# A change to a kernel

A Trainium2 kernel in raw Bass. Each change is traced through the code before it is run; then its result is given, and at the end why.

## The inputs

From the reference program:

~~~python
D_MODEL = 1024
BATCH = 1
SEQ = 1024
DEPTH = 1
CHUNK = 64
PLE_DIM = 256
NORM_EPS = 1e-6
NEG_INF = -1e30
GLA_HEADS = 4
GLA_DK = 128
GLA_DV = 256
GLA_GATE_RANK = 16
GLA_GATE_TEMP = 16.0
SWA_Q_HEADS = 16
SWA_KV_HEADS = 4
SWA_GROUP = SWA_Q_HEADS // SWA_KV_HEADS
SWA_HEAD_DIM = 64
SWA_WINDOW = 128
SWA_WINDOW_CHUNKS = SWA_WINDOW // CHUNK
PEER_HEADS = 8
PEER_NKEYS = 128
PEER_EXPERTS = PEER_NKEYS * PEER_NKEYS
PEER_QDIM = 256
PEER_HALF = PEER_QDIM // 2
PEER_TOPK = 16
PEER_TOKEN_BLOCK = 128
IN_SIZES = (GLA_HEADS * GLA_DK, GLA_HEADS * GLA_DK, GLA_HEADS * GLA_DV, GLA_HEADS * GLA_DV, GLA_GATE_RANK,
            SWA_Q_HEADS * SWA_HEAD_DIM, SWA_KV_HEADS * SWA_HEAD_DIM, SWA_KV_HEADS * SWA_HEAD_DIM)
IN_OFFSETS = tuple(sum(IN_SIZES[:i + 1]) for i in range(len(IN_SIZES) - 1))
IN_WIDTH = sum(IN_SIZES)
kernel_name = 'hybrid_gla_swa_peer_block'
_drawn_inputs = setup_inputs
def setup_inputs(seed: int = 0) -> dict:
    key = jax.random.key(seed)
    ks = jax.random.split(key, 24)
    f32 = jnp.float32
    L = DEPTH
    D = D_MODEL
    def nrm(k, shape, scale):
        return jax.random.normal(k, shape, f32) * scale
    def gain(k, shape):
        return 1.0 + 0.02 * jax.random.normal(k, shape, f32)
    return {
        'x': nrm(ks[0], (BATCH, SEQ, D), 1.0),
        'p': nrm(ks[1], (DEPTH, BATCH, SEQ, PLE_DIM), 1.0),
        'norm_mix': gain(ks[2], (L, D)),
        'w_in': nrm(ks[3], (L, D, IN_WIDTH), D ** -0.5),
        'w_gla_a2': nrm(ks[4], (L, GLA_GATE_RANK, GLA_HEADS * GLA_DK), GLA_GATE_RANK ** -0.5),
        'b_gla_a': 1.0 + nrm(ks[5], (L, GLA_HEADS * GLA_DK), 0.1),
        'gla_onorm': gain(ks[6], (L, GLA_DV)),
        'swa_sinks': nrm(ks[7], (L, SWA_Q_HEADS), 0.5),
        'w_gla_out': nrm(ks[8], (L, GLA_HEADS * GLA_DV, D), (GLA_HEADS * GLA_DV) ** -0.5),
        'w_swa_out': nrm(ks[9], (L, SWA_Q_HEADS * SWA_HEAD_DIM, D), (SWA_Q_HEADS * SWA_HEAD_DIM) ** -0.5),
        'w_branch_gate': nrm(ks[10], (L, D, 2 * D), D ** -0.5),
        'b_branch_gate': nrm(ks[11], (L, 2 * D), 0.02),
        'w_out': nrm(ks[12], (L, D, D), D ** -0.5),
        'norm_ffn': gain(ks[13], (L, D)),
        'peer_wq': nrm(ks[14], (L, D, PEER_HEADS * PEER_QDIM), D ** -0.5),
        'peer_subkeys': nrm(ks[15], (L, 2, PEER_NKEYS, PEER_HALF), PEER_HALF ** -0.5),
        'peer_u': nrm(ks[16], (L, PEER_EXPERTS, D), D ** -0.5),
        'peer_v': nrm(ks[17], (L, PEER_EXPERTS, D), 0.2),
        'norm_ple': gain(ks[18], (L, D)),
        'w_ple_gate': nrm(ks[19], (L, D, D), D ** -0.5),
        'w_ple_proj': nrm(ks[20], (L, PLE_DIM, D), PLE_DIM ** -0.5),
        'norm_final': gain(ks[21], (D,)),
    }
def setup_inputs(seed=0):
    import zlib
    import numpy as np
    out = dict(_drawn_inputs(seed))
    spreads = {}
    factors = {'norm_mix': 3.431,
     'b_gla_a': 2.963,
     'gla_onorm': 16.121,
     'swa_sinks': 64.0,
     'b_branch_gate': 8.0,
     'norm_ffn': 34.016,
     'norm_ple': 64.0,
     'norm_final': 7.544}
    for name, (base, spread) in spreads.items():
        noise = np.random.default_rng([zlib.crc32(name.encode()), seed]).standard_normal(out[name].shape)
        drawn = base * np.exp(spread * noise) if base else spread * noise
        out[name] = __import__('jax').numpy.asarray(drawn.astype(out[name].dtype))
    for name, factor in factors.items():
        out[name] = (out[name] * factor).astype(out[name].dtype)
    return out
~~~

## The kernel

This version passes the check below. Parts that the changes do not touch are left out, as marked.

~~~python
from contextlib import ExitStack
import numpy as np
import concourse.bass as bass
from concourse import mybir
ALU = mybir.AluOpType
ACT = mybir.ActivationFunctionType
AX = mybir.AxisListType
F32 = mybir.dt.float32
U32 = mybir.dt.uint32
P = 128
D = 1024
KT = D // P
SEQ = 1024
NTILE = SEQ // P
CHUNK = 64
EPS = 1e-6
GH, GDK, GDV, GRANK, GTEMP = 4, 128, 256, 16, 16.0
QH, KVH, HD = 16, 4, 64
GROUP = QH // KVH
BAND = 3 * CHUNK
FAR = 1e33
NH, NK, TOPK = 8, 128, 16
NHEAD = NTILE * NH
LOW = -3.0e38
SEGS = (1, 2, 2, 2, 1)
NSEG = len(SEGS)
TT = max(SEGS)
SEG = TT * P
AT = [sum(SEGS[:s]) for s in range(NSEG)]
PW = 256
RS = 3
DS = 3
TK = 11
NS = 10
HB = 2
STEPS = TOPK // 2
ROWS = NHEAD * TOPK
END = NHEAD * STEPS
PER_TILE = NH * STEPS
AHEAD = 2 * STEPS
ODD = tuple(range(1, TOPK, 2))
ON_PE = [(), ODD, ODD, ODD, ODD, ODD, ODD, ODD]
SPARE = 6
IS_PE = [at % TOPK in ON_PE[at // (NH * TOPK)] and at % (NH * TOPK) >= SPARE for at in range(ROWS)]
PE_UPTO, DVE_UPTO = [0], [0]
for _at in range(ROWS):
    PE_UPTO.append(PE_UPTO[-1] + IS_PE[_at])
    DVE_UPTO.append(DVE_UPTO[-1] + (not IS_PE[_at]))
GROUPS = ((0, 1), (2, 3), (4, 5), (6,), (7,))
HOST = {0: 2, 1: 3, 2: 4}
GUEST = {h: q for q, h in HOST.items()}
TAIL = ["T0", "T1", "pg0", "pg1", "pg2", "pg3", "pp", "T2"]
TILES_BY = [sum(len(g) for g in GROUPS[:q]) for q in range(len(GROUPS) + 1)]
def tiles_in(s, n):
    return len(GROUPS[s]) if n in TAIL else SEGS[s]
def front_names(s):
    tt = SEGS[s]
    names = ["nx", "hT0", "hT1", "ga", "gk0", "gk1", "la", "gv0", "gv1", "gv2", "gv3", "gq0", "gq1", "u0",
             "gr0", "gr1", "gr2", "gr3", "o0", "sk", "sv", "t0"]
    names += {1: ["sq0", "sq1", "lg0", "sq2", "ex0", "sq3", "va0", "bgg0", "lg1", "bgg1", "ex1", "glo0", "va1", "bgg2",
                  "glo1", "bgg3", "glo2", "bgs0", "glo3"],
              2: ["sq0", "o1", "sq1", "sq2", "t1", "sq3", "lg0", "bgg0", "ex0", "bgg1", "va0", "glo0", "lg1", "bgg2",
                  "ex1", "glo1", "va1", "bgg3", "lg2", "glo2", "ex2", "bgs0", "va2", "lg3", "glo3", "ex3", "bgs1",
                  "va3"],
              3: ["sq0", "o1", "sq1", "t1", "o2", "sq2", "t2", "lg0", "sq3", "ex0", "bgg0", "va0", "lg1", "bgg1",
                  "ex1", "glo0", "va1", "lg2", "bgg2", "ex2", "glo1", "va2", "lg3", "bgg3", "ex3", "glo2", "va3",
                  "lg4", "bgs0", "ex4", "va4", "lg5", "glo3", "ex5", "bgs1", "va5"]}[tt]
    names += (["bgs1"] if tt == 1 else []) + ["swo0", "bgs2", "swo1", "bgs3", "swo2", "swo3",
                                                     "wo0", "wo1", "wo2", "wo3", "rt", "hb0", "hb1", "wq0", "wq1"]
    if s in GUEST:
        names += ["T0", "wq2", "T1", "wq3", "pg0", "wq4", "pg1", "wq5", "pg2", "wq6", "pg3", "wq7", "pp", "wq8", "T2"]
    else:
        names += [f"wq{j}" for j in range(2, NH + 1)]
    return names
PIECES = ([f"{w}{c}" for w, n in (("gk", 2), ("gv", 4), ("gq", 2), ("gr", 4)) for c in range(n)] + ["sk", "sv"]
          + [f"{w}{c}" for w, n in (("sq", 4), ("bgg", 4), ("glo", 4), ("bgs", 4), ("swo", 4), ("wo", 4), ("wq", NH),
                                    ("pg", 4)) for c in range(n)] + ["pp"])
BEHIND = {"hT0": "nx", "la": "ga", "u0": "la", "o0": "u0", "t0": "o0", "o1": "t0", "t1": "o1", "o2": "t1", "t2": "o2",
          "T1": "T0", "T2": "pp", "wo0": "swo3", "rt": "wo3", "hb0": "rt", "bgg2": "glo0", "bgg3": "glo1",
          "bgs0": "glo2", "bgs1": "glo3", "bgs2": "swo0", "bgs3": "swo1", "swo2": "swo0", "swo3": "swo1",
          "glo2": "glo0", "glo3": "glo1"}
BEHIND.update({f"ex{b}": f"lg{b}" for b in range(2 * TT)})
BEHIND.update({f"va{b}": f"ex{b}" for b in range(2 * TT)})
BEHIND.update({f"lg{b + 1}": f"va{b}" for b in range(2 * TT - 1)})
def plan():
    found = []
    for s in range(NSEG):
        names = [(GUEST[s] if n in TAIL else s, n) for n in front_names(s)]
        last = [n for _, n in names].index("wq1")
        due = PER_TILE * AT[s] - AHEAD - 2
        begin = found[-1][0] + 1 if found else due - last
        at = {}
        for i, (of, n) in enumerate(names):
            step = begin + i * (due - begin) // last if i <= last else due + i - last
            step = max([step, *list(at.values())[-1:], at.get(BEHIND.get(n), step - 1) + 1])
            at[n] = step
            found.append((step, of, n))
    for q, tiles in enumerate(GROUPS):
        if q not in HOST:
            begin = max(found[-1][0] + 1, PER_TILE * (tiles[-1] + 1) + 4)
            found += [(begin + i, q, n) for i, n in enumerate(TAIL)]
    return found
PLAN = plan()
FIRST, LAST = PLAN[0][0], PLAN[-1][0] + 1
STEP_OF = {(s, n): at for at, s, n in PLAN}
AT_STEP = {}
for _at, _s, _n in PLAN:
    AT_STEP.setdefault(_at, []).append((_s, _n))
def feature_banks(tt):
    return [(0, 1)] if 2 * tt * P <= 512 else [(0,), (1,)]
def token_banks(tt):
    return [tuple(range(t, min(t + 2, tt))) for t in range(0, tt, 2)]
def bank_uses(s, n):
    tt = tiles_in(s, n)
# ... lines 115 to 136 left out
def has_vector_part(s, n):
    if n[:2] == "wq":
        return n != "wq0"
    return n in ("nx", "ga", "la", "u0", "o0", "o1", "o2", "T0", "pp", "T2", "wo3", "rt") or (
        n in ("t0", "t1") and int(n[1]) + 1 < SEGS[s]) or n[:2] in ("lg", "ex") or n[:3] in ("glo", "swo")
# ... lines 142 to 146 left out
LOADS = [((s, n), n, USES_END[s, n] - (len(token_banks(SEGS[s])) if n[:2] == "wq" and n != "wq0" else 0))
         for _, s, n in PLAN if n in PIECES]
BATCHES = [sum(2 * t for t in SEGS[:s]) for s in range(NSEG + 1)]
def seg_of(i):
    return max(s for s in range(NSEG) if AT[s] <= i)
class Count:
    def __init__(self):
        self.n = 0
    def next(self):
        self.n += 1
        return self.n
def build(nc, a, out):
    with ExitStack() as ctx:
        def sb(name, shape, dt=F32):
            return ctx.enter_context(nc.sbuf_tensor(name, shape, dt))
        def ps(name, shape):
            return ctx.enter_context(nc.psum_tensor(name, shape, F32))
        def sem(name):
            return ctx.enter_context(nc.semaphore(name))
        def dram(name, shape):
            return nc.dram_tensor(name, shape, F32, kind="Internal").ap()
# ... lines 168 to 191 left out
        def by_feature_tile(b):
            return b[:].rearrange("p (f n) -> p f n", f=KT)
        def by_token_tile(b):
            return b[:].rearrange("p (t n) -> p t n", t=TT)
        hT = by_feature_tile(bufA)
        x1 = by_token_tile(bufA)
        x2 = by_token_tile(bufA)
        gr = by_token_tile(bufB)
        yglT = bufB[:].rearrange("p (t f n) -> p f t n", t=TT, f=KT)
        h2 = by_token_tile(bufB)
# ... lines 202 to 209 left out
        tp = by_token_tile(bufQ)
        HALF = 512 * TT
# ... lines 212 to 226 left out
        junk = bufX[:, 2048:3072]
# ... lines 228 to 233 left out
        stat_h = sb("stat_h", [P, 3, TT])
        stat_t = sb("stat_t", [P, 3, 2 * TT])
# ... lines 236 to 253 left out
        gexp = sb("gexp", [P, 4, TOPK])
        gsum = sb("gsum", [P, 4, 1])
        ginv = sb("ginv", [P, 2, 1])
        dots = sb("dots", [P, 3, TOPK])
# ... lines 258 to 285 left out
        share_step = sem("share_step")
# ... lines 287 to 291 left out
        gelu_done = sem("gelu_done")
        wts_done = sem("wts_done")
# ... lines 294 to 306 left out
        CONST_READY = 16 * len(consts)
        SETUP = 5
# ... lines 309 to 312 left out
        def vector_done(eng, now, s, n):
            assert STEP_OF[s, n] < STEP_OF[now], (now, s, n)
            eng.wait_ge(vec_done, VEC_ORDER[s, n])
        def last_batch(s):
            return 2 * SEGS[s] - 1
        block = ctx.enter_context(nc.Block())
        @block.sync
        def _(sp):
            def tiles(t, s):
                return t[AT[s]:AT[s] + SEGS[s]].rearrange("t p d -> p t d")
            def x_rows(s):
                return x_t[:, AT[s]:AT[s] + SEGS[s], :]
            loaded = Count()
            def weights_for(n):
                while loaded.n < len(LOADS) and STEP_OF[LOADS[loaded.n][0]] <= n:
                    m = loaded.next() - 1
                    _, name, _ = LOADS[m]
                    if m >= RS:
                        sp.wait_ge(bank_full, LOADS[m - RS][2])
                    sp.dma_start(slab[:, m % RS, :], a["slabs"][PIECES.index(name)]).then_inc(slab_in[m % RS], 16)
            def after_stage(at, s, n):
                if at == 1 and n == "bgs3":
                    sp.wait_ge(bank_full, USES_END[s, "bgs3"])
                    sp.dma_start(x1[:, 0:SEGS[s], :], x_rows(s)).then_inc(xres_in, 16)
                if at == 2 and n == "swo3":
                    sp.wait_ge(vec_done, VEC_ORDER[s, "swo3"])
                    sp.dma_start(g_ffn, a["g_ffn"].partition_broadcast(P)).then_inc(gffn_in, 16)
                if at == 2 and n == "wo3":
                    sp.wait_ge(vec_done, VEC_ORDER[s, "wo3"])
                    sp.dma_start(tiles(x1_d, s), x1[:, 0:SEGS[s], :]).then_inc(x1_out, 16)
                if at == 2 and n == "rt":
                    sp.wait_ge(vec_done, VEC_ORDER[s, "rt"])
                    sp.dma_start(tiles(h_d, s), h2[:, 0:SEGS[s], :]).then_inc(h_out, 16)
                if at == 1 and n == f"wq{NH}" and s + 1 < NSEG:
                    sp.wait_ge(bank_full, USES_END[s, n])
                    sp.dma_start(xs[:, 0:SEGS[s + 1], :], x_rows(s + 1)).then_inc(x_in, 16)
                if at == 0 and n == "T0":
# ... lines 350 to 356 left out
                    for t in tiles_of:
                        sp.wait_ge(x2_out[t % 2], 16 * (t // 2 + 1))
                    sp.dma_start(x2[:, 0:tt, :], x2_d[t0:t0 + tt].rearrange("t p d -> p t d")).then_inc(x2_in, 16)
                    if s in HOST:
                        sp.wait_ge(bank_full, USES_END[HOST[s], f"va{last_batch(HOST[s])}"])
                    sp.dma_start(tpT[:, :, 0:tt * P], a["pT"][:, :, t0 * P:(t0 + tt) * P]).then_inc(tp_in, 16)
                    sp.dma_start(g_fin, a["g_fin"].partition_broadcast(P)).then_inc(gfin_in, 16)
                if at == 2 and n == "T2":
                    sp.wait_ge(vec_done, VEC_ORDER[s, "T2"])
                    t0, tt = GROUPS[s][0], len(GROUPS[s])
                    sp.dma_start(out_t[:, t0:t0 + tt, :], x2[:, 0:tt, :]).then_inc(tail_out, 16)
            sp.dma_start(xs[:, 0:SEGS[0], :], x_rows(0)).then_inc(x_in, 16)
            for dst, src in consts:
                sp.dma_start(dst, src).then_inc(const_in, 16)
            for n in range(FIRST, LAST + 3):
                i, at = divmod(n + 10, PER_TILE)
                if at == 0 and 0 <= i < NTILE:
                    sp.wait_ge(x1_out, 16 * (seg_of(i) + 1))
                    if i >= 2:
                        sp.wait_ge(x2_out[i % 2], 16 * (i // 2))
                    sp.dma_start(acc[:, i % 2, :], x1_d[i]).then_inc(acc_in[i % 2], 16)
                i, at = divmod(n + (10 if HB > 1 else 0), PER_TILE)
                if at == 0 and 0 <= i < NTILE:
                    sp.wait_ge(h_out, 16 * (seg_of(i) + 1))
                    if i >= HB:
                        sp.wait_ge(dot_done, (i - HB + 1) * NH * TOPK)
                    sp.dma_start(hbuf[:, i % HB, :], h_d[i]).then_inc(h_in[i % HB], 16)
                i, at = divmod(n - 3, PER_TILE)
                if at == 0 and 1 <= i <= NTILE:
                    sp.wait_ge(x2_done, i)
                    sp.dma_start(x2_d[i - 1], acc[:, (i - 1) % 2, :]).then_inc(x2_out[(i - 1) % 2], 16)
# ... lines 388 to 409 left out
        def _(pe):
# ... lines 411 to 413 left out
            def bank_for():
                n = used.next() - 1
                if n >= 2:
                    pe.wait_ge(emptied, n - 1)
                return bank[:, n % 2, :]
            def emptied_through(s, n):
                pe.wait_ge(emptied, USES_END[s, n])
            def next_piece():
                n = pieces.next() - 1
                pe.wait_ge(slab_in[n % RS], 16 * (n // RS + 1))
                return slab[:, n % RS, :].rearrange("p (k n) -> p k n", k=KT)
            def turned(src, f0, tt):
                for f in range(f0, f0 + 4, 2):
                    for gs in feature_banks(tt):
                        b = bank_for()
                        for g in gs:
                            for t in range(tt):
                                c0 = ((g - gs[0]) * tt + t) * P
                                m = nc.tensor.transpose(b[:, c0:c0 + P], src[:, t, (f + g) * P:(f + g) * P + P],
                                                        ident[:])
                        m.then_inc(bank_full, 1)
            def by_feature(src, tt):
                w = next_piece()
                for gs in feature_banks(tt):
                    b = bank_for()
                    for g in gs:
                        o = b[:, (g - gs[0]) * tt * P:(g - gs[0] + 1) * tt * P]
                        for k in range(KT):
                            m = mm(o, w[:, k, g * P:g * P + P], src(k), start=(k == 0), stop=(k == KT - 1))
                    m.then_inc(bank_full, 1)
            def by_token(src, tt):
                w = next_piece()
                for ts in token_banks(tt):
                    b = bank_for()
                    for t in ts:
                        c0 = (t - ts[0]) * PW
                        for k in range(KT):
                            m = mm(b[:, c0:c0 + PW], src[:, k, t * P:t * P + P], w[:, k, :],
                                   start=(k == 0), stop=(k == KT - 1))
                    m.then_inc(bank_full, 1)
            def features(src, tt):
                return lambda k: src[:, k, 0:tt * P]
            def u_of(t):
                for half in range(2):
                    r0 = half * CHUNK
                    for h in range(GH):
                        m = mm(uw[half][:, h, :], kdec[r0:r0 + CHUNK, t, h * GDK:h * GDK + GDK],
                               gv[r0:r0 + CHUNK, t, h * GDV:h * GDV + GDV], start=True, stop=True)
                    m.then_inc(u_full, 1)
            def o_of(t):
                for half in range(2):
                    r0 = half * CHUNK
                    c0 = t * P + r0
                    for h in range(GH):
                        m = mm(ow[r0:r0 + CHUNK, h, :], gqT[:, h, c0:c0 + CHUNK], state[:, half, h, :],
                               start=True, stop=True)
                m.then_inc(o_full, 1)
            def turn_o():
                for odd in range(2):
                    b = bank_for()
                    for j in range(4):
                        f = 2 * j + odd
                        m = nc.tensor.transpose(b[:, j * P:j * P + P], otok[:, f * P:f * P + P], ident[:])
                    m.then_inc(bank_full, 1)
            def logits(batch):
                t = batch // 2
                for e in range(2):
                    g = 2 * (batch % 2) + e
                    r0 = (g % 2) * HD
                    for j in range(GROUP):
                        o = wide[:, 2 * e + j // 2, (j % 2) * BAND:(j % 2) * BAND + BAND]
                        m = mm(o, sqT[r0:r0 + HD, (g // 2) * GROUP + j, t * P:t * P + P],
                               skT[r0:r0 + HD, g // 2, t * P:t * P + BAND], start=True, stop=True)
                m.then_inc(logit_full, 1)
            def values(batch):
                t = batch // 2
                for e in range(2):
                    g = 2 * (batch % 2) + e
                    r0 = (g % 2) * HD
                    for half in range(2):
                        b = bank_for()
                        for j in range(2):
                            for blk in range(2):
                                c0 = (2 * j + blk) * P
                                m = nc.tensor.transpose(b[:, c0:c0 + P], probs[:, GROUP * e + 2 * half + j,
                                                                              blk * P:blk * P + P], ident[:])
                        m.then_inc(bank_full, 1)
                    pe.wait_ge(emptied, used.n)
                    b = bank_for()
                    for blk in range(2):
                        m = mm(b[r0:r0 + HD, :], sv[:, t + blk, g * HD:g * HD + HD], pT[:, :, blk, :],
                               start=(blk == 0), stop=(blk == 1))
                    m.then_inc(bank_full, 1)
            def stage(s, n):
# ... lines 508 to 510 left out
                if kind == "hT":
                    if c == 0:
                        pe.wait_ge(scaled, AT[s] + tt)
                    turned(xs, 4 * c, tt)
                elif n == "ga":
# ... lines 516 to 611 left out
            def add_row(at):
                i = at // (NH * TOPK)
                m = PE_UPTO[at]
                first, last = PE_UPTO[i * NH * TOPK], PE_UPTO[(i + 1) * NH * TOPK] - 1
                if m == first and i:
                    pe.wait_ge(x2_done, i)
                pe.wait_ge(diag_done, m + 1)
                pe.wait_ge(uv_in[at % NS], (at // NS + 1) * 16)
                for c in range(2):
                    ins = mm(ysum[:, c, :], diag[:, m % DS, :], uv[:, at % NS, D + c * 512:D + c * 512 + 512],
                             start=(m == first), stop=(m == last))
                ins.then_inc(v_used_pe, 1)
            rows_due = []
            def add_rows():
                while rows_due:
                    add_row(rows_due.pop(0))
# ... lines 628 to 636 left out
        def _(act):
# ... lines 638 to 641 left out
            def full():
                n = used.next()
                act.wait_ge(bank_full, n)
                return bank[:, (n - 1) % 2, :]
            def copied(dst, src, **kw):
                fn(dst, src, kw.pop("func", ACT.Copy), **kw).then_inc(emptied, 1)
            def square_sums(out, pieces):
                for src, dst in pieces:
                    if squares.n:
                        act.wait_ge(squared, squares.n)
                    squares.next()
                    fn(out[:, 0:src.shape[-1]], src, ACT.Square, accum_out=dst).then_inc(squared, 1)
                act.wait_ge(squared, squares.n)
            def root(dst, src, width):
                fn(dst, src, ACT.Sqrt, bias=eps[:], scale=1.0 / width).then_inc(root_done, 1)
            def pair(dst, f, tt, **kw):
                for gs in feature_banks(tt):
                    copied(dst[:, f + gs[0]:f + gs[-1] + 1, 0:tt * P],
                           full()[:, 0:len(gs) * tt * P].rearrange("p (f n) -> p f n", f=len(gs)), **kw)
            def rows(dst, c, tt, **kw):
                for ts in token_banks(tt):
                    copied(dst[:, ts[0]:ts[-1] + 1, c * PW:c * PW + PW],
                           full()[:, 0:len(ts) * PW].rearrange("p (t n) -> p t n", t=len(ts)), **kw)
            def scaled_pair(dst, f, tt, gain):
                for gs in feature_banks(tt):
                    b = full()
                    for g in gs:
                        m = fn(dst[:, f + g, 0:tt * P], b[:, (g - gs[0]) * tt * P:(g - gs[0] + 1) * tt * P], ACT.Copy,
                               scale=gain[:, f + g:f + g + 1])
                    m.then_inc(emptied, 1)
            def sigmoids(slot, f, b0, tt):
                for gs in feature_banks(tt):
                    b = full()
                    for g in gs:
                        m = fn(gates[:, slot, g, 0:tt * P], b[:, (g - gs[0]) * tt * P:(g - gs[0] + 1) * tt * P],
                               ACT.Sigmoid, bias=b_bg[:, b0 + f + g:b0 + f + g + 1])
                    m.then_inc(emptied, 1)
            def window_exps():
                for j in range(2 * GROUP):
                    fn(probs[:, j, CHUNK:256], probs[:, j, CHUNK:256], ACT.Exp, bias=sm[:, 1, j:j + 1],
                       accum_out=sm[:, 3, j:j + 1]).then_inc(window_exp, 1)
                fn(sm[:, 4, :], sm[:, 2, :], ACT.Exp).then_inc(window_exp, 1)
            def window_out(batch):
                t = batch // 2
                for e in range(2):
                    g = 2 * (batch % 2) + e
                    r0 = (g % 2) * HD
                    for half in range(2):
                        copied(pT[:, 2 * half:2 * half + 2, :, :].rearrange("p j b n -> p (j b) n"),
                               full().rearrange("p (j n) -> p j n", n=P))
                    copied(yswT[r0:r0 + HD, (g // 2) * GROUP:(g // 2) * GROUP + GROUP, t * P:t * P + P],
                           full()[r0:r0 + HD, :].rearrange("p (j n) -> p j n", j=GROUP))
            def turn_o(t):
                for odd in range(2):
                    copied(yglT[:, odd:8:2, t, :], full().rearrange("p (f n) -> p f n", f=4),
                           scale=g_on[:, odd:odd + 1])
            def ring_free(now, s, i):
                if i >= 2:
                    vector_done(act, now, s, f"glo{i - 2}" if i < 6 else f"swo{i - 6}")
            def stage(s, n):
                tt, now = tiles_in(s, n), (s, n)
                kind, c = (n[:-1], int(n[-1])) if n[-1].isdigit() else (n, 0)
                if n == "nx":
                    act.wait_ge(x_in, 16 * (s + 1))
                    square_sums(junk, [(xs[:, t, :], stat_x[:, 0, t:t + 1]) for t in range(tt)])
                    root(stat_x[:, 1, 0:tt], stat_x[:, 0, 0:tt], D)
                elif kind == "hT":
                    if c == 0:
                        vector_done(act, now, s, "nx")
                        for t in range(tt):
                            fn(xs[:, t, :], xs[:, t, :], ACT.Copy, scale=stat_x[:, 2, t:t + 1]).then_inc(scaled, 1)
                        if s:
                            act.wait_ge(x1_out, 16 * s)
                        if s - 1 in GUEST:
                            act.wait_ge(tail_out, 16 * (GUEST[s - 1] + 1))
                    for f in range(4 * c, 4 * c + 4, 2):
                        scaled_pair(hT, f, tt, g_mix)
                elif n == "ga":
# ... lines 720 to 722 left out
                    for t in range(tt):
                        b = full()
                        fn(zs[:, t, :], b, ACT.Copy)
                        copied(loga[:, t, :], b, func=ACT.Abs)
                    act.wait_ge(emptied, used.n)
                    gate_ops.next()
                    fn(loga[:, 0:tt, :], loga[:, 0:tt, :], ACT.Exp, scale=-1.0).then_inc(gate_step, 1)
                    act.wait_ge(gate_step, gate_ops.n)
                    gate_ops.next()
                    fn(loga[:, 0:tt, :], loga[:, 0:tt, :], ACT.Ln, bias=1.0).then_inc(gate_step, 1)
                elif kind == "gk":
                    rows(kdec, c, tt)
# ... lines 735 to 743 left out
                elif kind == "gr":
                    if c == 0 and s:
                        act.wait_ge(h_out, 16 * s)
                    rows(gr, c, tt, func=ACT.Silu)
                elif kind == "o":
                    if c:
                        vector_done(act, now, s, f"o{c - 1}")
                    act.wait_ge(o_full, AT[s] + c + 1)
                    square_sums(junk_o, [(ow[:, h, :], gstat[:, 0, h:h + 1]) for h in range(GH)])
                    root(gstat[:, 1, :], gstat[:, 0, :], GDV)
# ... lines 754 to 776 left out
                    ring_free(now, s, 4 + c)
                    pair(branch[:, c % 2], 0, tt)
                elif kind == "wo":
                    rows(h2, c, tt)
                elif n == "rt":
                    vector_done(act, now, s, "wo3")
                    root(stat_h[:, 1, 0:tt], stat_h[:, 0, 0:tt], D)
                elif kind == "hb":
                    for f in range(4 * c, 4 * c + 4, 2):
                        pair(h2T, f, tt)
                elif kind == "wq":
                    if c < NH:
                        pair(pq[:, c % 2], 0, tt)
                    if c:
                        if c >= 3:
                            vector_done(act, now, s, f"wq{c - 2}")
                        rows(ysc[:, (c - 1) % 2], 0, tt)
                elif n == "T0":
                    act.wait_ge(x2_in, 16 * (s + 1))
                    square_sums(junk, [(x2[:, t, :], stat_t[:, 0, t:t + 1]) for t in range(tt)])
                    root(stat_t[:, 1, 0:tt], stat_t[:, 0, 0:tt], D)
                elif n == "T1":
                    vector_done(act, now, s, "T0")
                    if s in HOST:
                        act.wait_ge(h_out, 16 * (HOST[s] + 1))
                    elif s:
                        vector_done(act, now, s - 1, "T2")
                    for t in range(tt):
                        fn(tn[:, t, :], x2[:, t, :], ACT.Copy, scale=stat_t[:, 2, t:t + 1]).then_inc(tail_scaled, 1)
                    for f in range(0, KT, 2):
                        scaled_pair(thT, f, tt, g_ple)
                elif kind == "pg":
                    rows(tn, c, tt, func=ACT.Sigmoid)
                elif n == "pp":
                    for q in range(2):
                        for t in range(tt):
                            copied(tp[:, t, 512 * q:512 * q + 512], full())
                elif n == "T2":
                    vector_done(act, now, s, "pp")
                    root(stat_t[:, 1, TT:TT + tt], stat_t[:, 0, TT:TT + tt], D)
            def peer_exp(m):
                act.wait_ge(topk_step, TK * m + 6)
                if m >= 4:
                    act.wait_ge(wts_done, STEPS * (m - 3))
                fn(gexp[:, m % 4, :], tv[:], ACT.Exp, bias=negmax[:], accum_out=gsum[:, m % 4, :]).then_inc(topk_exp, 1)
            def gelu(n):
                g, at = divmod(n, STEPS)
                part = dots[:, g % 3, 2 * at:2 * at + 2]
                act.wait_ge(dot_done, 2 * n + 2)
                fn(part, part, ACT.Gelu_apprx_tanh).then_inc(gelu_done, 1)
            def diagonal(at):
                g, k = divmod(at, TOPK)
                m = PE_UPTO[at]
                act.wait_ge(wts_done, at // 2 + 1)
                if m >= DS:
                    act.wait_ge(v_used_pe, m - DS + 1)
                fn(diag[:, m % DS, :], ident[:], ACT.Copy, scale=dots[:, g % 3, k:k + 1]).then_inc(diag_done, 1)
            act.wait_ge(const_in, CONST_READY)
            act.wait_ge(setup, SETUP)
            for n in range(FIRST, LAST + 1):
                for at in (2 * (n - 2), 2 * (n - 2) + 1):
                    if 0 <= at < ROWS and IS_PE[at]:
                        diagonal(at)
                if 0 <= n - 1 < END:
                    gelu(n - 1)
                g, at = divmod(n, STEPS)
                if at == 4 and 0 <= g + 2 < NHEAD:
                    peer_exp(g + 2)
                for s, name in AT_STEP.get(n - 1, []):
                    stage(s, name)
                    assert used.n == USES_END[s, name], (s, name)
        @block.vector
        def _(dve):
            v = nc.vector
# ... lines 851 to 853 left out
            def step(ins):
                steps.next()
                ins.then_inc(vec_step, 1)
            def settle():
                if steps.n:
                    dve.wait_ge(vec_step, steps.n)
            def inverse(dst, src):
                dve.wait_ge(root_done, roots.next())
                step(v.reciprocal(dst, src))
            def states(s, t):
                for half in range(2):
                    settle()
                    dve.wait_ge(u_full, 2 * (AT[s] + t) + half + 1)
                    for h in range(GH):
                        step(v.scalar_tensor_tensor(
                            out=state[:, half, h, :], in0=state[:, 1 - half, h, :],
                            scalar=dec[:, h, 2 * t + half:2 * t + half + 1], in1=uw[half][:, h, :],
                            op0=ALU.mult, op1=ALU.add))
            def gated_o(t):
                inverse(gstat[:, 2, :], gstat[:, 1, :])
                settle()
                for h in range(GH):
                    step(v.scalar_tensor_tensor(
                        out=otok[:, h * GDV:h * GDV + GDV], in0=ow[:, h, :], scalar=gstat[:, 2, h:h + 1],
                        in1=gr[:, t, h * GDV:h * GDV + GDV], op0=ALU.mult, op1=ALU.mult))
# ... lines 879 to 899 left out
            def normed_probs(s, batch):
                dve.wait_ge(window_exp, WEXP * (BATCHES[s] + batch + 1))
                step(v.tensor_tensor(sm[:, 3, :], sm[:, 3, :], sm[:, 4, :], ALU.add))
                settle()
                step(v.reciprocal(sm[:, 4, :], sm[:, 3, :]))
                settle()
                step(v.tensor_tensor(probs[:, :, CHUNK:256], probs[:, :, CHUNK:256],
                                     sm[:, 4, :].unsqueeze(2).broadcast_to([P, 2 * GROUP, BAND]), ALU.mult))
# ... lines 908 to 924 left out
            def stage(s, n):
# ... lines 926 to 951 left out
                elif kind == "swo":
                    part = (slice(None), slice(0, 2), slice(0, tt * P))
                    mp = mT[:, 2 * c:2 * c + 2, 0:tt * P]
                    step(v.tensor_tensor(branch[:, c % 2][part], branch[:, c % 2][part], gates[:, c % 2][part],
                                         ALU.mult))
                    if c == 0 and s + 1 < NSEG:
                        step(v.tensor_copy(skT[:, :, 0:CHUNK], skT[:, :, tt * P:tt * P + CHUNK]))
                        step(v.tensor_copy(sv[:, 0, :], sv[:, tt, :]))
                    settle()
                    step(v.tensor_tensor(mp, mp, branch[:, c % 2][part], ALU.add))
                elif n == "wo3":
                    dve.wait_ge(xres_in, 16 * (s + 1))
                    step(v.tensor_tensor(x1[:, 0:tt, :], x1[:, 0:tt, :], h2[:, 0:tt, :], ALU.add))
                    settle()
                    for t in range(tt):
                        step(v.scalar_tensor_tensor(out=h2[:, t, :], in0=x1[:, t, :], scalar=1.0, in1=x1[:, t, :],
                                                    op0=ALU.mult, op1=ALU.mult, accum_out=stat_h[:, 0, t:t + 1]))
                elif n == "rt":
                    inverse(stat_h[:, 2, 0:tt], stat_h[:, 1, 0:tt])
                    settle()
                    dve.wait_ge(gffn_in, 16 * (s + 1))
                    for t in range(tt):
                        step(v.scalar_tensor_tensor(out=h2[:, t, :], in0=x1[:, t, :], scalar=stat_h[:, 2, t:t + 1],
                                                    in1=g_ffn, op0=ALU.mult, op1=ALU.mult))
                elif kind == "wq":
                    largest(s, c - 1)
                elif n == "T0":
                    inverse(stat_t[:, 2, 0:tt], stat_t[:, 1, 0:tt])
                elif n == "pp":
                    step(v.tensor_tensor(tp[:, 0:tt, :], tp[:, 0:tt, :], tn[:, 0:tt, :], ALU.mult))
                    settle()
                    step(v.tensor_tensor(x2[:, 0:tt, :], x2[:, 0:tt, :], tp[:, 0:tt, :], ALU.add))
                    settle()
                    for t in range(tt):
                        step(v.scalar_tensor_tensor(out=tp[:, t, :], in0=x2[:, t, :], scalar=1.0, in1=x2[:, t, :],
                                                    op0=ALU.mult, op1=ALU.mult,
                                                    accum_out=stat_t[:, 0, TT + t:TT + t + 1]))
                elif n == "T2":
                    inverse(stat_t[:, 2, TT:TT + tt], stat_t[:, 1, TT:TT + tt])
                    settle()
                    dve.wait_ge(gfin_in, 16 * (s + 1))
                    for t in range(tt):
                        step(v.scalar_tensor_tensor(out=x2[:, t, :], in0=x2[:, t, :],
                                                    scalar=stat_t[:, 2, TT + t:TT + t + 1],
                                                    in1=g_fin, op0=ALU.mult, op1=ALU.mult))
                settle()
                dve.sem_inc(vec_done, 1)
            def topk(m, j):
                base = TK * m
                i, h = divmod(m, NH)
                slot = i - AT[seg_of(i)]
                val = vals[:, slot, h]
                if base + j:
                    dve.wait_ge(topk_step, base + j)
                if j == 0:
                    ins = v.tensor_tensor(cand.rearrange("p (i j) -> p i j", i=TOPK),
                                          val[:, 0, :].unsqueeze(2).broadcast_to([P, TOPK, TOPK]),
                                          val[:, 1, :].unsqueeze(1).broadcast_to([P, TOPK, TOPK]), ALU.add)
                elif j == 1:
                    if m:
                        dve.wait_ge(topk_exp, m)
                    ins = v.max(tv[:, 0:8], cand)
                elif j == 2:
                    ins = v.max_index(pos[:, 0:8], tv[:, 0:8], cand)
                elif j == 3:
                    ins = v.match_replace(cand, tv[:, 0:8], cand, LOW)
                elif j == 4:
                    ins = v.max(tv[:, 8:16], cand)
                elif j == 5:
                    v.max_index(pos[:, 8:16], tv[:, 8:16], cand)
                    ins = v.tensor_scalar(negmax[:], tv[:, 0:1], -1.0, None, ALU.mult)
                elif j == 6:
                    v.tensor_scalar(posi[:, 0], pos[:], 4, None, ALU.logical_shift_right)
                    v.tensor_scalar(posi[:, 1], pos[:], 15, None, ALU.bitwise_and)
                    ins = v.tensor_copy(lidf[:], lidx[:, slot, h])
                elif j == 7:
                    ins = v.tensor_copy(posf[:], posi[:])
                elif j == 8:
                    ins = v.tensor_tensor(hot[:], iota16[:].unsqueeze(1).unsqueeze(1).broadcast_to([P, 2, TOPK, TOPK]),
                                          posf[:].unsqueeze(3).broadcast_to([P, 2, TOPK, TOPK]), ALU.is_equal)
                elif j == 9:
                    ins = v.tensor_tensor(hot[:], hot[:], lidf[:].unsqueeze(2).broadcast_to([P, 2, TOPK, TOPK]), ALU.mult)
                else:
                    ins = v.tensor_reduce(picked[:].rearrange("p q k -> p (q k)"),
                                          hot[:].rearrange("p q k i -> p (q k) i"), AX.X, ALU.add)
                ins.then_inc(topk_step, 1)
            def numbers(m):
                dve.wait_ge(topk_step, TK * (m + 1))
                if m >= 4:
                    dve.wait_ge(v_used_pe, PE_UPTO[(m - 3) * TOPK])
                    dve.wait_ge(v_used_dve, DVE_UPTO[(m - 3) * TOPK])
                v.scalar_tensor_tensor(out=idx[:, m % 4, :], in0=picked[:, 0, :], scalar=float(NK),
                                       in1=picked[:, 1, :], op0=ALU.mult, op1=ALU.add).then_inc(idx_ready, 1)
            def topk_at(n, at):
                m, within = divmod(2 * n + at, TOPK)
                if 0 <= m + 2 < NHEAD:
                    if within < TK:
                        topk(m + 2, within)
                    elif within == TK:
                        numbers(m + 2)
            def dot(at):
                g, k = divmod(at, TOPK)
                i = g // NH
                if at % (NH * TOPK) == 0:
                    dve.wait_ge(h_in[i % HB], 16 * (i // HB + 1))
                if g >= 3 and k == 0:
                    dve.wait_ge(diag_done, PE_UPTO[(g - 2) * TOPK])
                dve.wait_ge(uv_in[at % NS], (at // NS + 1) * 16)
                row = uv[:, at % NS, 0:D]
                v.scalar_tensor_tensor(out=row, in0=row, scalar=1.0, in1=hbuf[:, i % HB, :], op0=ALU.mult, op1=ALU.mult,
                                       accum_out=dots[:, g % 3, k:k + 1]).then_inc(dot_done, 1)
            def shares(m, j):
                if j == 0:
                    dve.wait_ge(topk_exp, m + 1)
                    v.reciprocal(ginv[:, m % 2, :], gsum[:, m % 4, :]).then_inc(share_step, 1)
                else:
                    dve.wait_ge(share_step, 2 * m + 1)
                    v.tensor_scalar(gexp[:, m % 4, :], gexp[:, m % 4, :], ginv[:, m % 2, :], None, ALU.mult
                                    ).then_inc(share_step, 1)
            def weights(n):
                g, at = divmod(n, STEPS)
                part = slice(2 * at, 2 * at + 2)
                dve.wait_ge(gelu_done, n + 1)
                dve.wait_ge(share_step, 2 * g + 2)
                v.tensor_tensor(dots[:, g % 3, part], dots[:, g % 3, part], gexp[:, g % 4, part], ALU.mult
                                ).then_inc(wts_done, 1)
            def add_row(at):
                g, k = divmod(at, TOPK)
                i = g // NH
                m = DVE_UPTO[at]
                dve.wait_ge(wts_done, at // 2 + 1)
                if m:
                    dve.wait_ge(v_used_dve, m)
                if m == DVE_UPTO[i * NH * TOPK]:
                    dve.wait_ge(acc_in[i % 2], 16 * (i // 2 + 1))
                row = acc[:, i % 2, :]
                v.scalar_tensor_tensor(out=row, in0=uv[:, at % NS, D:2 * D], scalar=dots[:, g % 3, k:k + 1], in1=row,
                                       op0=ALU.mult, op1=ALU.add).then_inc(v_used_dve, 1)
            def second_residual(i):
                last = (i + 1) * NH * TOPK
                dve.wait_ge(v_used_dve, DVE_UPTO[last])
                if PE_UPTO[last] == PE_UPTO[last - NH * TOPK]:
                    dve.sem_inc(x2_done, 1)
                else:
                    dve.wait_ge(v_used_pe, PE_UPTO[last])
                    halves = acc[:, i % 2, :].rearrange("p (c n) -> p c n", c=2)
                    v.tensor_tensor(halves, halves, ysum[:], ALU.add).then_inc(x2_done, 1)
# ... lines 1099 to 1103 left out
            dve.wait_ge(setup, SETUP)
            dve.wait_ge(const_in, CONST_READY)
            for n in range(FIRST, LAST + 1):
                for at in range(2):
                    if 0 <= n < END:
                        dot(2 * n + at)
                    if at == 0 and 0 <= n - 1 < END:
                        weights(n - 1)
                    topk_at(n, at)
                for at in (2 * (n - 1), 2 * (n - 1) + 1):
                    if 0 <= at < ROWS and not IS_PE[at]:
                        add_row(at)
                for s, name in AT_STEP.get(n - 1, []):
                    if has_vector_part(s, name):
                        stage(s, name)
                g, at = divmod(n, STEPS)
                if at >= 6 and 0 <= g + 2 < NHEAD:
                    shares(g + 2, at - 6)
                i, at = divmod(n - 2, PER_TILE)
                if at == 0 and 1 <= i <= NTILE:
                    second_residual(i - 1)
WEXP = 2 * GROUP + 1
def shape_tables():
    q = np.arange(P)[:, None]
    k = np.arange(P)[None, :]
    tri = ((q // CHUNK == k // CHUNK) & (q > k)).astype(np.float32)
    chunk_of = (q // CHUNK == np.arange(2)[None, :]).astype(np.float32)
    col = np.arange(BAND)[None, :]
    near = (col // CHUNK == q // CHUNK) | (col // CHUNK == q // CHUNK + 1)
    far = np.abs(q - (col - CHUNK)).astype(np.float32)
    later = np.where(near, far, FAR).astype(np.float32)
    first = np.where(near & (col >= CHUNK), far, FAR).astype(np.float32)
    return {"ident": np.eye(P, dtype=np.float32), "tri": tri, "chunk_of": chunk_of,
            "dist": np.stack([first, later], 1), "iota16": np.arange(TOPK, dtype=np.float32)}
def kernel(**inputs):
# ... lines 1139 to 1141 left out
    def feature_major(g, n):
        return np.ascontiguousarray(g.reshape(n, P).T)
    def by_rows(w):
        return w.reshape(-1, P, w.shape[1]).transpose(1, 0, 2).reshape(P, -1)
    w = a["w_in"][0]
    at = np.cumsum([0, 512, 512, 1024, 1024, GRANK, 1024, 256, 256])
# ... lines 1148 to 1174 left out
    aps = {k: nc.dram_tensor(f"in_{k}", v.shape, F32, kind="ExternalInput").ap() for k, v in arrays.items()}
    out = nc.dram_tensor("out_0", (SEQ, D), F32, kind="ExternalOutput").ap()
# ... lines 1177 to 1180 left out
~~~

## The check

Each version is built for the chip and then run in the instruction-level simulator with its race detector on. The run must end, and the outputs must be finite and agree with the reference within bounds. A version can fail by a data race, a semaphore race, a deadlock, NaN or inf, wrong values, a read of memory that it has not written, or a refusal by the build. The simulator fills memory that was never written with NaN and refuses most reads of bytes that still belong to an earlier tile.

## Change 1, to the kernel above

~~~diff
--- before.py
+++ after.py
@@ -37,9 +37,11 @@
 ROWS = NHEAD * TOPK
 END = NHEAD * STEPS
 PER_TILE = NH * STEPS
-AHEAD = 2 * STEPS
+AHEAD = 12
+AT_ONCE = -5
 ODD = tuple(range(1, TOPK, 2))
-ON_PE = [(), ODD, ODD, ODD, ODD, ODD, ODD, ODD]
+MOST = tuple(k for k in range(TOPK) if k % 4)
+ON_PE = [(1, 4, 7, 10, 13), ODD, ODD, ODD, ODD, MOST, MOST, MOST]
 SPARE = 6
 IS_PE = [at % TOPK in ON_PE[at // (NH * TOPK)] and at % (NH * TOPK) >= SPARE for at in range(ROWS)]
 PE_UPTO, DVE_UPTO = [0], [0]
@@ -87,11 +89,12 @@
     for s in range(NSEG):
         names = [(GUEST[s] if n in TAIL else s, n) for n in front_names(s)]
         last = [n for _, n in names].index("wq1")
-        due = PER_TILE * AT[s] - AHEAD - 2
+        due = PER_TILE * AT[s] - AHEAD - 2 if s else AT_ONCE - 2
+        gap = 2 if s in GUEST else 1
         begin = found[-1][0] + 1 if found else due - last
         at = {}
         for i, (of, n) in enumerate(names):
-            step = begin + i * (due - begin) // last if i <= last else due + i - last
+            step = begin + i * (due - begin) // last if i <= last else due + gap * (i - last)
             step = max([step, *list(at.values())[-1:], at.get(BEHIND.get(n), step - 1) + 1])
             at[n] = step
             found.append((step, of, n))
@@ -369,13 +372,13 @@
             for dst, src in consts:
                 sp.dma_start(dst, src).then_inc(const_in, 16)
             for n in range(FIRST, LAST + 3):
-                i, at = divmod(n + 10, PER_TILE)
+                i, at = divmod(n + 5, PER_TILE)
                 if at == 0 and 0 <= i < NTILE:
                     sp.wait_ge(x1_out, 16 * (seg_of(i) + 1))
                     if i >= 2:
                         sp.wait_ge(x2_out[i % 2], 16 * (i // 2))
                     sp.dma_start(acc[:, i % 2, :], x1_d[i]).then_inc(acc_in[i % 2], 16)
-                i, at = divmod(n + (10 if HB > 1 else 0), PER_TILE)
+                i, at = divmod(n + (5 if HB > 1 else 0), PER_TILE)
                 if at == 0 and 0 <= i < NTILE:
                     sp.wait_ge(h_out, 16 * (seg_of(i) + 1))
                     if i >= HB:
@@ -780,6 +783,7 @@
                     rows(h2, c, tt)
                 elif n == "rt":
                     vector_done(act, now, s, "wo3")
+                    square_sums(junk, [(x1[:, t, :], stat_h[:, 0, t:t + 1]) for t in range(tt)])
                     root(stat_h[:, 1, 0:tt], stat_h[:, 0, 0:tt], D)
                 elif kind == "hb":
                     for f in range(4 * c, 4 * c + 4, 2):
@@ -813,17 +817,24 @@
                             copied(tp[:, t, 512 * q:512 * q + 512], full())
                 elif n == "T2":
                     vector_done(act, now, s, "pp")
+                    square_sums(junk, [(x2[:, t, :], stat_t[:, 0, TT + t:TT + t + 1]) for t in range(tt)])
                     root(stat_t[:, 1, TT:TT + tt], stat_t[:, 0, TT:TT + tt], D)
             def peer_exp(m):
                 act.wait_ge(topk_step, TK * m + 6)
                 if m >= 4:
                     act.wait_ge(wts_done, STEPS * (m - 3))
                 fn(gexp[:, m % 4, :], tv[:], ACT.Exp, bias=negmax[:], accum_out=gsum[:, m % 4, :]).then_inc(topk_exp, 1)
-            def gelu(n):
+            def weights(n):
                 g, at = divmod(n, STEPS)
                 part = dots[:, g % 3, 2 * at:2 * at + 2]
                 act.wait_ge(dot_done, 2 * n + 2)
                 fn(part, part, ACT.Gelu_apprx_tanh).then_inc(gelu_done, 1)
+                if n % STEPS == 0:
+                    act.wait_ge(share_step, 2 * g + 2)
+                act.wait_ge(gelu_done, n + 1)
+                for k in (2 * at, 2 * at + 1):
+                    m = fn(dots[:, g % 3, k:k + 1], dots[:, g % 3, k:k + 1], ACT.Copy, scale=gexp[:, g % 4, k:k + 1])
+                m.then_inc(wts_done, 1)
             def diagonal(at):
                 g, k = divmod(at, TOPK)
                 m = PE_UPTO[at]
@@ -838,10 +849,12 @@
                     if 0 <= at < ROWS and IS_PE[at]:
                         diagonal(at)
                 if 0 <= n - 1 < END:
-                    gelu(n - 1)
-                g, at = divmod(n, STEPS)
-                if at == 4 and 0 <= g + 2 < NHEAD:
-                    peer_exp(g + 2)
+                    weights(n - 1)
+                m, at = divmod(n + AHEAD - 4, STEPS)
+                if at == 0 and 1 <= m < NHEAD:
+                    peer_exp(m)
+                if n == AT_ONCE + 1:
+                    peer_exp(0)
                 for s, name in AT_STEP.get(n - 1, []):
                     stage(s, name)
                     assert used.n == USES_END[s, name], (s, name)
@@ -962,10 +975,6 @@
                 elif n == "wo3":
                     dve.wait_ge(xres_in, 16 * (s + 1))
                     step(v.tensor_tensor(x1[:, 0:tt, :], x1[:, 0:tt, :], h2[:, 0:tt, :], ALU.add))
-                    settle()
-                    for t in range(tt):
-                        step(v.scalar_tensor_tensor(out=h2[:, t, :], in0=x1[:, t, :], scalar=1.0, in1=x1[:, t, :],
-                                                    op0=ALU.mult, op1=ALU.mult, accum_out=stat_h[:, 0, t:t + 1]))
                 elif n == "rt":
                     inverse(stat_h[:, 2, 0:tt], stat_h[:, 1, 0:tt])
                     settle()
@@ -981,11 +990,6 @@
                     step(v.tensor_tensor(tp[:, 0:tt, :], tp[:, 0:tt, :], tn[:, 0:tt, :], ALU.mult))
                     settle()
                     step(v.tensor_tensor(x2[:, 0:tt, :], x2[:, 0:tt, :], tp[:, 0:tt, :], ALU.add))
-                    settle()
-                    for t in range(tt):
-                        step(v.scalar_tensor_tensor(out=tp[:, t, :], in0=x2[:, t, :], scalar=1.0, in1=x2[:, t, :],
-                                                    op0=ALU.mult, op1=ALU.mult,
-                                                    accum_out=stat_t[:, 0, TT + t:TT + t + 1]))
                 elif n == "T2":
                     inverse(stat_t[:, 2, TT:TT + tt], stat_t[:, 1, TT:TT + tt])
                     settle()
@@ -1043,12 +1047,16 @@
                 v.scalar_tensor_tensor(out=idx[:, m % 4, :], in0=picked[:, 0, :], scalar=float(NK),
                                        in1=picked[:, 1, :], op0=ALU.mult, op1=ALU.add).then_inc(idx_ready, 1)
             def topk_at(n, at):
-                m, within = divmod(2 * n + at, TOPK)
-                if 0 <= m + 2 < NHEAD:
+                m, within = divmod(2 * (n + AHEAD) + at, TOPK)
+                if 1 <= m < NHEAD:
                     if within < TK:
-                        topk(m + 2, within)
+                        topk(m, within)
                     elif within == TK:
-                        numbers(m + 2)
+                        numbers(m)
+                if (n, at) == (AT_ONCE, 0):
+                    for piece in range(TK):
+                        topk(0, piece)
+                    numbers(0)
             def dot(at):
                 g, k = divmod(at, TOPK)
                 i = g // NH
@@ -1068,13 +1076,6 @@
                     dve.wait_ge(share_step, 2 * m + 1)
                     v.tensor_scalar(gexp[:, m % 4, :], gexp[:, m % 4, :], ginv[:, m % 2, :], None, ALU.mult
                                     ).then_inc(share_step, 1)
-            def weights(n):
-                g, at = divmod(n, STEPS)
-                part = slice(2 * at, 2 * at + 2)
-                dve.wait_ge(gelu_done, n + 1)
-                dve.wait_ge(share_step, 2 * g + 2)
-                v.tensor_tensor(dots[:, g % 3, part], dots[:, g % 3, part], gexp[:, g % 4, part], ALU.mult
-                                ).then_inc(wts_done, 1)
             def add_row(at):
                 g, k = divmod(at, TOPK)
                 i = g // NH
@@ -1107,8 +1108,6 @@
                 for at in range(2):
                     if 0 <= n < END:
                         dot(2 * n + at)
-                    if at == 0 and 0 <= n - 1 < END:
-                        weights(n - 1)
                     topk_at(n, at)
                 for at in (2 * (n - 1), 2 * (n - 1) + 1):
                     if 0 <= at < ROWS and not IS_PE[at]:
@@ -1116,9 +1115,11 @@
                 for s, name in AT_STEP.get(n - 1, []):
                     if has_vector_part(s, name):
                         stage(s, name)
-                g, at = divmod(n, STEPS)
-                if at >= 6 and 0 <= g + 2 < NHEAD:
-                    shares(g + 2, at - 6)
+                m, at = divmod(n + AHEAD, STEPS)
+                if at >= 6 and 1 <= m < NHEAD:
+                    shares(m, at - 6)
+                if n in (AT_ONCE + 2, AT_ONCE + 3):
+                    shares(0, n - AT_ONCE - 2)
                 i, at = divmod(n - 2, PER_TILE)
                 if at == 0 and 1 <= i <= NTILE:
                     second_residual(i - 1)
~~~

### Trace

1. Hunks in order.
   - `AHEAD` goes 16 to 12 and `AT_ONCE = -5` is new. `ON_PE` gives tile 0 PE rows and gives tiles 5 to 7 `MOST`, which touches `diag`, `ysum`, `diag_done`, `v_used_pe`.
   - `plan`: `due` for s=0 is -7, and `gap` is 2 in host segments.
   - sync: the `acc` and `hbuf` loads move from 64i-10 to 64i-5.
   - scalar `rt` and `T2`: squares are summed into `junk`, `stat_h`, `stat_t`. The vector squares in `wo3` and `pp` go.
   - `weights` moves from vector to scalar (`dots`, `gexp`, `wts_done`).
   - `peer_exp`, `topk_at`, `shares` are rescheduled, with head 0 done at once.

2. Plan, s=0. `begin = due - last` gives one stage per step: wo3 -12, rt -11, hb0 -10, hb1 -9, wq0 -8, wq1 -7, wq2 -6, up to wq8 at 0. Vector runs a stage one loop later, so `largest(0,0)` runs at n=-6 and `largest(0,1)` at n=-5.

3. Does head 0 read `vals` too early? `(n, at) == (AT_ONCE, 0)` runs all 11 pieces at n=-5, after n=-6. Each piece after head 0's first waits `topk_step, base + j`, so the in-engine reads among the pieces are ordered. Head 1 starts where 2(n+12)=16, n=-4, after `largest(0,1)` at -5. At n=-5 the quotient m is 0 and is skipped, so nothing runs twice.

4. Can `topk(1,1)` hang? It sits at n=-4, at=1, and waits `topk_exp, 1`. `peer_exp(0)` is in scalar loop -4, before that loop's stages, and waits `topk_step` 6 from vector loop -5. Scalar's earlier work is stage wq2, whose producers are behind it. No cycle.

5. General heads.
   - `topk(m,5)` is at n=8m-10, `peer_exp(m)` at 8m-8, `shares(m,0)` and `(m,1)` at 8m-6 and 8m-5, `numbers(m)` at 8m-7, first dot at 8m.
   - `topk(m,1)` at 8m-12 waits exp(m-1), run at 8m-16.
   - For m=0, shares fall at -3 and -2, before m=1's at 2 and 3, so the counts 2m+1 and 2m+2 still hold.
   - For m=63 the same order holds. `idx` slot m%4 is still protected by both `v_used` waits.

6. Later segments. s=1: begin 1, due 50, last 64. Items 59 to 64 give wo3 46, rt 47 (BEHIND), hb0 48, hb1 48, wq0 49, wq1 50. `largest(1,0)` runs at 51, and topk(8,0) at 64-12=52. The last tile-0 read of `lidx`, topk(7,6), is at 47, so the write at 51 is behind it.
   With gap 2 (s=2, due 178), wq_j is at 178+4(j-1), so head h is ready at 179+4h and read at 180+8h. T2 lands at 208, and s=3 begins at 209 with due 306, which is room enough. `vector_done` asserts strict steps: wq{c-2} before wq{c}, T0 before T1 and pp before T2 are all strict.

7. Tails. T0 for tiles 0,1 is at step 180, and x2 of tile 1 is finished at n=130. T0 of tiles 4,5 is at 436 against 386. Tile 6: 465 against 450. Tile 7: 516 against 514.

8. sync loads. Tile 0 loads at n=-5, while the stores after wo3 and rt, two steps behind, are issued at -10 and -9. Tile 1 loads at 59 against 48 and 49. Slot reuse waits on `x2_out`, issued at 64(i-1)+3. `hbuf` waits `dot_done` at (i-1)·128, reached by vector loop 64(i-1)-1.

9. `weights` on scalar. Gelu waits `dot_done, 2n+2`. The Copies wait `gelu_done, n+1`, and at each group's first pair `share_step, 2g+2`. Both Copies are ScalarE, and the PSUM page of the Trainium skill describes that queue as strict FIFO. The single increment sits on the second, as in `scaled_pair`. Operands are SBUF with a [P,1] scale, which is legal.
   Removed waits: vector's `gelu_done` and `share_step`. Its `add_row` still waits `wts_done, at // 2 + 1`, which follows both.

10. Does vector overwrite `dots[:, g % 3]` while scalar still writes group g-3? At dot 16g, vector's last `add_row` was row 16g-4 (k=12) or later, on vector even under `MOST`. That needed `wts_done` 8g-1, beyond the 8(g-2) that group g-3 needs. Diagonal reads are covered by `diag_done, PE_UPTO[(g - 2) * TOPK]`.

11. `gexp` and `gsum` reuse: `peer_exp(m)` waits `wts_done, STEPS * (m - 3)`. Those weights followed `share_step` of m-4, so both share instructions of that slot have ended. `ginv`: `shares(m-1,1)` waited 2m-1, so `shares(m-2,1)`, count 2m-2, is done.

12. PE rows. In tile 0, rows below `SPARE` stay on vector; row 7 is first, with `start=(m == first)`, m=0. `second_residual(0)` now waits `v_used_pe, PE_UPTO[128]` and adds `ysum`. Tile 1's first PE row waits `x2_done, 1`. So PE writes and the vector read of `ysum` are ordered.
    `MOST`: diagonals come 1,2,1,2 per step. With DS=3, diagonal m waits for row m-3, always two steps back (three under ODD). The PE's row loop is left out. If its rows lag diagonals by no more than a step there is no cycle, and nothing printed makes the lag larger.

13. Squares at `rt`. `vector_done(act, now, s, "wo3")` orders `x1`, and `square_sums` waits `squared` before `root`. Vector overwrites `h2` only after `root_done`. The x1 store only reads. `h2` no longer takes the product, and nobody needed it.
    At `T2`, `x2` is ordered by `vector_done` pp and overwritten after `root_done`. `stat_t` columns TT+t match the reader.

14. Is `junk`, bufX 2048:3072, free at rt? Live then are, among others, x1 (bufA), h2 (bufB), the carried skT, sv and `state`, and `g_ffn`, loaded after swo3. The carries also live across `nx`, where junk is written already. mT, branch and gates are dead once wo3 is added. The place of `g_ffn` is left out; were it in that range, its DMA would race the write of the squares. No printed line puts it there.
    At T2, `g_fin` is in use, but its DMA is issued at T0, where scalar writes junk with no order between them. So g_fin lies elsewhere. tn, thT and tp are finished by pp.

15. Weighing. Waits, counts and slots close for first, middle and last trips. The riskiest new access is the `junk` write at rt, closed for the computed buffers by the wo3 wait but open for the unseen place of `g_ffn`. Next comes the tighter `diag` ring, with its slack of two steps. Neither gives a failure on the printed lines, so the forecast is a pass, with a race as the main alternative.

Verdict before the run: it passes the check (chance of passing: 66 in 100).

### Result

The version deadlocked.

~~~text
DeadlockException: Deadlock detected!
simulate(): machine quiescent with 6 timeline(s) still parked — deadlock:
  Core 0: SP waits for an instruction of its own.
  Core 0: SP is stuck at I-688 (EventSemaphore, just before kernel.py:362): tail_out (Sem153) is 32 and must be >= 48. SP I-695 (DMACopy, kernel.py:370) would add 16, but comes 5 instructions after this wait, on the same engine; 2 more instructions would add to it.
  Core 0: DVE is stuck at I-26279 (Reciprocal, kernel.py:875): root_done (Sem112) is 24 and must be >= 25. ACT I-18450 (Activation, kernel.py:659) would add 1, but comes 3 instructions after I-18447, where ACT is stuck; 3 more instructions would add to it.
  Core 0: ACT is stuck at I-18447 (EventSemaphore, just before kernel.py:656): x2_in (Sem150) is 48 and must be >= 64. SP I-689 (DMACopy, kernel.py:362) would add 16, but comes 1 instruction after I-688, where SP is stuck; 1 more instruction would add to it.
  Core 0: PL is stuck at I-4539 (RegisterMove, just before kernel.py:408): v_used_pe (Sem143) is 487 and must be >= 488. PE I-12476 (Matmult, kernel.py:624) would add 1, but comes 11 instructions after I-12461, where PE is stuck; 70 more instructions would add to it.
  Core 0: PE is stuck at I-12461 (EventSemaphore, just before kernel.py:435): tail_scaled (Sem114) is 6 and must be >= 7. ACT I-18464 (Activation, kernel.py:809) would add 1, but comes 13 instructions after I-18447, where ACT is stuck; 1 more instruction would add to it.
~~~

## Trying a fix

SP waits for `tail_out` 48 before the `x2` load that would raise `x2_in` to 64; ACT, needing 64 for `T0` of group 3, has 48. The third store, group 2's `T2`, comes five instructions later on SP. Recounted from `plan`: segment 4 has `due` 434, and `gap` 2 puts group 2's `T2` at 464. Group 3 begins at max(465, 452) = 465. The load goes with stage 0, likely loop 465, and the store with stage 2, likely 466. The kernel before the change had `T2` at 445 and `T0` at 452. So `gap` set it off. Trace step 7 compared 465 only with `x2`. A repair can put `T0` after the store: starting a tail three steps after the stage before it keeps `gap` and also guards group 4, already at 516.

~~~diff
--- before.py
+++ after.py
@@ -101,5 +101,5 @@
     for q, tiles in enumerate(GROUPS):
         if q not in HOST:
-            begin = max(found[-1][0] + 1, PER_TILE * (tiles[-1] + 1) + 4)
+            begin = max(found[-1][0] + 3, PER_TILE * (tiles[-1] + 1) + 4)
             found += [(begin + i, q, n) for i, n in enumerate(TAIL)]
     return found
~~~

Group 3 now takes steps 467 to 474, so its load follows the store at 466 whatever the order inside one loop. Group 4 stays at 516, and `LAST`, the use order and every count stay the same. The blocked engines then have their producers ahead of them. The risk is a fault hidden behind the stop: a race on `junk` in a left-out buffer, or the last `MOST` rows. Most of the schedule had already run, so a pass is likelier. Chance of passing: 77 in 100.

The patched version passed the check.

The run confirms that group 3's tail now gets past the wait; the patched version was not run on a chip. The patch cures the fault: the load now follows the store that it needs, and `gap` stays. The tail of tile 6 starts two plan steps later than in the failed version, three after group 2's `T2`. The loops 465 and 466 rest on left-out lines, which is why the try calls them likely. The `tail_out` wait is also on a left-out line, but the message gives it and its place before the store. A start at `+ 2` was not run.

## Why change 1 failed

The deciding rule comes from the message: an engine cannot pass a wait that only its own later instruction meets. The order, store before reload, is needed, since every group's `x2` is `bufA`. Before the change, the second term of the `max` kept the reload behind the store. The Trainium skill, in its page on debugging hangs, lists unsatisfiable semaphore waits as a cause, so a chip would hang too (not run).

The trace in hindsight. Step 7 has the right number for tile 6, but sets it only against the time when that tile's `x2` is finished, and not against the preceding group's T2, whose store SP issues later than T2's own step. Step 6 worked out the doubled spacing for s=2 and set its T2 only against the room for segment 3; it did not carry the spacing to the last host segment.

Step 15's "Waits, counts and slots close for first, middle and last trips" was thus false. Its open doubt, `junk` against `g_ffn`, is unchanged in the patched version, which ran clean under the race detector.

To carry over. When a plan change moves stages, recompute for each reused buffer the loop in which a queue issues the old contents' store and the loop in which it waits for that store before the reload. In that queue's order the store must come before the wait. A `max` in the plan may have supplied the slack.
